# A change to a kernel

A Trainium2 kernel in Tile for eight cores. Each change is traced through the code before it is run; then its result is given, and at the end why.

## The inputs

From the reference program:

~~~python
D_MODEL = 2048
BATCH = 1
SEQ = 256
DEPTH = 1
F32 = jnp.float32
CHUNK = 64
N_META = 16
N_MIXERS = 3
CONV_WIDTH = 31
MLA_HEADS = D_MODEL // 128
MLA_Q_LORA = D_MODEL // 4
MLA_KV_LORA = D_MODEL // 8
MLA_NOPE = 128
MLA_ROPE = 64
MLA_V = 128
ROPE_THETA = 10000.0
Q_BLOCK = 128
HGRN_HEAD_DIM = 128
HGRN_HEADS = D_MODEL // HGRN_HEAD_DIM
HGRN_BLOCK = 16
N_EXPERTS = 32
N_GROUPS = 4
EXPERTS_PER_GROUP = N_EXPERTS // N_GROUPS
TOP_K = 2
EXPERT_FF = D_MODEL // 4
MOE_BLOCK = 256
DEEPNORM_ALPHA = (2 * DEPTH) ** 0.25
DEEPNORM_BETA = (8 * DEPTH) ** -0.25
N_CONV_LAYERS = len(range(0, DEPTH, N_MIXERS))
N_MLA_LAYERS = len(range(1, DEPTH, N_MIXERS))
N_HGRN_LAYERS = len(range(2, DEPTH, N_MIXERS))
LN_EPS = 1e-5
RMS_EPS = 1e-6
kernel_name = 'hybrid_chunk_causal_conv_mla_hgrn2_moe'
~~~

The reference program's inputs, by name, type and shape, before any split over the cores:

~~~text
x: bfloat16 [1, 256, 2048]
meta_tokens: bfloat16 [16, 2048]
ln_mix_g: bfloat16 [1, 2048]
ln_mix_b: bfloat16 [1, 2048]
ln_ffn_g: bfloat16 [1, 2048]
ln_ffn_b: bfloat16 [1, 2048]
conv_pw1_w: bfloat16 [1, 2048, 4096]
conv_pw1_b: bfloat16 [1, 4096]
conv_dw_w: bfloat16 [1, 31, 2048]
conv_dw_b: bfloat16 [1, 2048]
conv_ln_g: bfloat16 [1, 2048]
conv_ln_b: bfloat16 [1, 2048]
conv_pw2_w: bfloat16 [1, 2048, 2048]
conv_pw2_b: bfloat16 [1, 2048]
mla_wdq: bfloat16 [0, 2048, 512]
mla_q_norm_g: bfloat16 [0, 512]
mla_wuq: bfloat16 [0, 512, 3072]
mla_wdkv: bfloat16 [0, 2048, 320]
mla_kv_norm_g: bfloat16 [0, 256]
mla_wukv: bfloat16 [0, 256, 4096]
mla_wo: bfloat16 [0, 2048, 2048]
hgrn_w_in: bfloat16 [0, 2048, 8192]
hgrn_lb_logits: bfloat16 [1, 2048]
hgrn_norm_g: bfloat16 [0, 128]
hgrn_wo: bfloat16 [0, 2048, 2048]
router_w: bfloat16 [2048, 32]
router_b: bfloat16 [32]
moe_w_gate: bfloat16 [1, 32, 2048, 512]
moe_w_up: bfloat16 [1, 32, 2048, 512]
moe_w_down: bfloat16 [1, 32, 512, 2048]
~~~

## The kernel

This version passes the check below.

~~~python
import contextlib
from concourse import bass, mybir
from concourse.replica_groups import PhysicalAddress, get_dma_mask_from_physical, logical_to_physical_core_id
BF = mybir.dt.bfloat16
F32 = mybir.dt.float32
AF = mybir.ActivationFunctionType
ALU = mybir.AluOpType
AX = mybir.AxisListType
CORES = ("core_a", "core_b", "hbm")
D = 2048
T = 256
L = 272
NM = 16
KT = 16
W = 31
FF = 512
C = 64
ALPHA = 2.0 ** 0.25
LN_EPS = 1e-5
NA = 31
NB = 28
HOLD = 82
class Bump:
    def __init__(self, pool):
        self.pool, self.at = pool, 0
    def tile(self, shape, dtype, name):
        n = 2 if dtype == BF else 4
        for x in shape[1:]:
            n *= x
        t = self.pool.tile(shape, dtype, name=name, offset=self.at)
        self.at += -(-n // 32) * 32
        return t
def input_shard_spec():
    return {
        "conv_dw_w": (None, None, CORES),
        "conv_dw_b": (None, CORES),
        "conv_ln_g": (None, CORES),
        "conv_ln_b": (None, CORES),
        "conv_pw2_w": (None, None, CORES),
        "conv_pw2_b": (None, CORES),
        "moe_w_gate": (None, CORES, None, None),
        "moe_w_up": (None, CORES, None, None),
        "moe_w_down": (None, CORES, None, None),
    }
def kernel(tc, ins, outs):
    nc = tc.nc
    V, S, G, PE, SP = nc.vector, nc.scalar, nc.gpsimd, nc.tensor, nc.sync
    out = outs[0]
    with (
        tc.sbuf_pool(name="keep", bufs=1) as keep,
        tc.sbuf_pool(name="wa", bufs=NA) as wa,
        tc.sbuf_pool(name="moe", bufs=2) as moe,
        tc.sbuf_pool(name="spare", bufs=4) as spare,
        tc.psum_pool(name="ps", bufs=8) as psum,
        contextlib.ExitStack() as outer,
    ):
        def ps(name, shape=(128, 512), dt=F32):
            return psum.tile(list(shape), dt, tag="ps", name=name)
        every0 = keep.tile([128, 8, 4], F32, name="every0")
        ex1 = keep.tile([128, 4096], BF, name="ex1")
        ex2 = keep.tile([128, 4096], BF, name="ex2")
        every2 = keep.tile([128, 8, 2, 34], F32, name="every2")
        every1 = ex1[:].rearrange("p (r c t) -> p r c t", r=8, c=2)
        everyh = [ex2[:, t * 2048:(t + 1) * 2048].rearrange("p (r f) -> p r f", r=8) for t in range(2)]
        every3 = ex2[:].rearrange("p (h r f) -> p h r f", h=2, r=8)
        cst = keep.tile([128, 104], F32, name="cst")
        identb = keep.tile([128, 128], BF, name="identb")
        identf = keep.tile([128, 128], F32, name="identf")
        onesb = keep.tile([128, 128], BF, name="onesb")
        mhalf = keep.tile([128, 2], F32, name="mhalf")
        upper = keep.tile([128, 128], BF, name="upper")
        iota_s = keep.tile([128, C], F32, name="iota_s")
        iota8 = keep.tile([128, 8], F32, name="iota8")
        red = keep.tile([128, 2, 32], BF, name="red")
        own = keep.tile([128, 2, 32], BF, name="own")
        quad = keep.tile([128, 128], F32, name="quad")
        epsr = keep.tile([1, 130], F32, name="epsr")
        bsel = keep.tile([4, 128], BF, name="bsel")
        lnv = keep.tile([128, 4, 512], BF, name="lnv")
        gcon = keep.tile([128, 32], F32, name="gcon")
        bcon = keep.tile([128, 32], F32, name="bcon")
        rbias = keep.tile([128, 32], BF, name="rbias")
        msf = keep.tile([128, 2, 34], F32, name="msf")
        sgt = keep.tile([128, 2, 2, 128], BF, name="sgt")
        G.memset(identf[:], 0.0)
        G.affine_select(out=identf[:], in_=identf[:], compare_op=ALU.not_equal, fill=1.0, base=0,
                        pattern=[[-1, 128]], channel_multiplier=1)
        V.tensor_copy(identb[:], identf[:])
        V.memset(onesb[:], 1.0)
        wide = keep.tile([128, 512], BF, name="wide")
        V.memset(wide[:], 0.0)
        G.memset(mhalf[:], -0.5)
        with tc.collective(
            replica_groups=[list(range(8))],
            shared_outs=[every0[:], ex1[:], ex2[:], every2[:]],
            sems=12,
        ) as cc:
            def send(i, dst, src, acq=None, **kw):
                inc = cc.remote_dma_broadcast_einops(dst, src, remote_sem=cc.sems[i], **kw)
                cc.wait_inc(cc.sems[i], inc, acquire=[acq if acq is not None else dst])
            slot_no, hold = [0], []
            def chunks(srcs):
                i = slot_no[0] % (NA + NB)
                first = slot_no[0] < NA + NB
                slot_no[0] += 1
                wt = (wa if i < NA else wb).tile([128, 2, 512], BF, tag="w", name=f"w{slot_no[0]}")
                if first:
                    for h in range(2):
                        load = SP.dma_start(out=wt[:, h], in_=srcs[h * 128:(h + 1) * 128, :])
                        if 2 * i + h == HOLD:
                            tc.add_manual_dep(load.ins, hold[0].ins.name, mybir.DependencyInfo(
                                mybir.DependencyClass.Sync, mybir.DependencyReason.DATA), reason="lets the sends pass")
                elif srcs.shape[1] == 512:
                    SP.dma_start(out=wt[:], in_=srcs.rearrange("(h p) f -> p h f", p=128))
                else:
                    SP.dma_start(out=wt[:].rearrange("p h f -> p (h f)").rearrange("p (k f) -> p k f", f=256),
                                 in_=srcs.rearrange("(k p) f -> p k f", p=128))
                return wt
            if True:
                cl = outer.enter_context(tc.sbuf_pool(name="cl", bufs=1))
                conv, late = Bump(cl), Bump(cl)
                early_cm = tc.sbuf_pool(name="early", bufs=1)
                early = early_cm.__enter__()
                xin = early.tile([128, 2, D], BF, name="xin")
                meta = early.tile([NM, D], BF, name="meta")
                w1 = early.tile([128, KT, 2, 256], BF, name="w1")
                w2 = conv.tile([128, KT, 256], BF, name="w2")
                sm = early.tile([68, 128], BF, name="sm")
                sm2 = early.tile([36, 128], BF, name="sm2")
                rw = conv.tile([128, KT, 32], BF, name="rw")
                gb2 = conv.tile([128, 2, KT], BF, name="gb2")
                rwo = conv.tile([128, 2, 32], BF, name="rwo")
                vec4 = conv.tile([4, 4, 512], BF, name="vec4")
                hres = conv.tile([128, 2, T], F32, name="hres")
                msh = conv.tile([128, 2, T], BF, name="msh")
                grw = conv.tile([128, 2, 32], F32, name="grw")
                xres = conv.tile([128, 2, T], BF, name="xres")
                b2 = conv.tile([128, T], BF, name="b2")
                for c in range(2):
                    S.dma_start(out=sm[c * 31:(c + 1) * 31, :], in_=ins["conv_dw_w"][0, :, c * 128:(c + 1) * 128])
                S.dma_start(out=xin[:, 0], in_=ins["x"][0, 0:128, :])
                S.dma_start(out=xin[:, 1], in_=ins["x"][0, 128:256, :])
                pid = SP.partition_id()
                for ag in range(2):
                    SP.dma_start(out=sm[62 + 2 * ag:64 + 2 * ag, :],
                                 in_=ins["conv_pw1_b"][0, bass.ds(pid * 256 + ag * D, 256)].rearrange("(c p) -> c p", p=128))
                SP.dma_start(out=sm[66:68, :], in_=ins["conv_dw_b"][0, :].rearrange("(c p) -> c p", p=128))
                SP.dma_start(out=meta[:], in_=ins["meta_tokens"][:, :])
                G.dma_start(out=sm2[0:2, :], in_=ins["conv_ln_g"][0, :].rearrange("(c p) -> c p", p=128))
                G.dma_start(out=sm2[2:4, :], in_=ins["conv_ln_b"][0, :].rearrange("(c p) -> c p", p=128))
                G.dma_start(out=sm2[4:20, :], in_=ins["ln_mix_g"][0, :].rearrange("(c p) -> c p", p=128))
                G.dma_start(out=sm2[20:36, :], in_=ins["ln_mix_b"][0, :].rearrange("(c p) -> c p", p=128))
                for kk in range(4):
                    for ag in range(2):
                        SP.dma_start(
                            out=w1[:, kk * 4:(kk + 1) * 4, ag, :],
                            in_=ins["conv_pw1_w"][0, kk * 512:(kk + 1) * 512, bass.ds(pid * 256 + ag * D, 256)].rearrange(
                                "(k p) f -> p k f", p=128),
                        )
                    if kk == 1:
                        SP.dma_start(out=b2[:], in_=ins["conv_pw2_b"][0, :].partition_broadcast(128))
                        SP.dma_start(out=rwo[:], in_=ins["router_w"][bass.ds(pid * 256, 256), :].rearrange(
                            "(c p) e -> p c e", p=128))
                for kk in range(4):
                    SP.dma_start(out=w2[:, kk * 4:(kk + 1) * 4],
                                 in_=ins["conv_pw2_w"][0, kk * 512:(kk + 1) * 512, :].rearrange("(k p) f -> p k f", p=128))
                    if kk < 2:
                        SP.dma_start(
                            out=xres[:, kk],
                            in_=ins["x"][0, :, bass.ds(pid * 256, 256)].rearrange("(s t p) f -> t s p f", t=2, p=16)[kk])
                    elif kk == 2:
                        SP.dma_start(out=rbias[:], in_=ins["router_b"][:].partition_broadcast(128))
                G.memset(upper[:], 0.0)
                G.affine_select(out=upper[:], in_=upper[:], compare_op=ALU.is_gt, fill=1.0, base=1,
                                pattern=[[-1, 128]], channel_multiplier=1)
                G.iota(iota_s[:], pattern=[[1, C]], base=0, channel_multiplier=0, allow_small_or_imprecise_dtypes=True)
                G.iota(iota8[:], pattern=[[1, 8]], base=0, channel_multiplier=0, allow_small_or_imprecise_dtypes=True)
                G.memset(bsel[:], 1.0)
                G.affine_select(out=bsel[:], in_=bsel[:], compare_op=ALU.is_ge, fill=0.0, base=0,
                                pattern=[[1, 128]], channel_multiplier=-32)
                G.affine_select(out=bsel[:], in_=bsel[:], compare_op=ALU.is_ge, fill=0.0, base=31,
                                pattern=[[-1, 128]], channel_multiplier=32)
                G.dma_start(out=rw[:], in_=ins["router_w"][:, :].rearrange("(p k) e -> p k e", k=KT))
                G.dma_start(out=gb2[:, 0], in_=ins["ln_mix_g"][0, :].rearrange("(p k) -> p k", k=KT))
                G.dma_start(out=gb2[:, 1], in_=ins["ln_mix_b"][0, :].rearrange("(p k) -> p k", k=KT))
                for i, n in enumerate(["ln_mix_g", "ln_mix_b", "ln_ffn_g", "ln_ffn_b"]):
                    G.dma_start(out=vec4[:, i, :], in_=ins[n][0, :].rearrange("(b f) -> b f", f=512))
                pwarm = ps("pwarm")
                sgd = early.tile([128, 1], F32, name="sgd")
                S.activation(sgd[:], mhalf[:, 0:1], AF.Sigmoid)
                for i in range(6):
                    PE.matmul(pwarm[:], lhsT=onesb[:], rhs=wide[:], start=True, stop=True)
                xT = early.tile([128, KT, L], BF, name="xT")
                for g0 in range(0, KT, 3):
                    n = min(3, KT - g0)
                    tp = ps(f"tp{g0}", (128, 3, L), BF)
                    for i in range(n):
                        k = g0 + i
                        cs = slice(k * 128, (k + 1) * 128)
                        PE.transpose(tp[:, i, 16:144], xin[:, 0, cs], identb[:])
                        PE.transpose(tp[:, i, 144:272], xin[:, 1, cs], identb[:])
                        PE.transpose(tp[:, i, 0:16], meta[:, cs], identb[0:16, 0:16])
                    if (g0 // 3) % 2 == 0:
                        V.tensor_copy(xT[:, g0:g0 + n, :], tp[:, 0:n, :])
                    else:
                        S.copy(xT[:, g0:g0 + n, :], tp[:, 0:n, :])
                    if g0 == 3:
                        tps = ps("tps", (128, 68), BF)
                        PE.transpose(tps[:], sm[:], identb[0:68, 0:68])
                        V.tensor_copy(cst[:, 0:68], tps[:])
                dg = early.tile([128, 2 * W, 128], BF, name="dg")
                for j in range(2 * W):
                    dj, sj = dg[:, j, :], cst[:, j:j + 1]
                    if j % 8 in (2, 6):
                        G.tensor_scalar(out=dj, in0=identb[:], scalar1=sj, scalar2=None, op0=ALU.mult)
                    elif j % 8 in (0, 4):
                        S.activation(dj, identb[:], AF.Copy, scale=sj)
                    else:
                        V.tensor_scalar(out=dj, in0=identb[:], scalar1=sj, scalar2=None, op0=ALU.mult)
                u = early.tile([128, 2, 14 + L], BF, name="u")
                G.memset(u[:, :, 0:14], 0.0)
                p1 = [[ps(f"p1_{ag}{c}", (128, L)) for c in range(2)] for ag in range(2)]
                lag = 5
                for kk in range(KT + lag):
                    for c, k in ((0, kk), (1, kk - lag)):
                        if 0 <= k < KT:
                            for ag in range(2):
                                PE.matmul(p1[ag][c][:], lhsT=w1[:, k, ag, c * 128:(c + 1) * 128], rhs=xT[:, k, :],
                                          start=(k == 0), stop=(k == KT - 1))
                sg = early.tile([128, 2, L], F32, name="sg")
                for c in range(2):
                    S.activation(sg[:, c], p1[1][c][:], AF.Sigmoid, bias=cst[:, 64 + c:65 + c])
                    V.scalar_tensor_tensor(out=u[:, c, 14:14 + L], in0=p1[0][c][:], scalar=cst[:, 62 + c:63 + c],
                                           in1=sg[:, c], op0=ALU.add, op1=ALU.mult)
                tps2 = ps("tps2", (128, 36), BF)
                PE.transpose(tps2[:], sm2[:], identb[0:36, 0:36])
                V.tensor_copy(cst[:, 68:104], tps2[:])
                v = conv.tile([128, 2, T], F32, name="v")
                vv = conv.tile([128, 2, 2, T], BF, name="vv")
                pst = ps("pst", (128, 2, 2))
                for c in range(2):
                    pc = ps(f"pc{c}", (128, T))
                    for j in range(W):
                        PE.matmul(pc[:], lhsT=dg[:, c * W + j, :], rhs=u[:, c, j:j + T], start=(j == 0), stop=(j == W - 1))
                    S.activation(vv[:, c, 1], pc[:], AF.Square, bias=cst[:, 66 + c:67 + c])
                    V.tensor_scalar(out=v[:, c], in0=pc[:], scalar1=cst[:, 66 + c:67 + c], scalar2=None, op0=ALU.add)
                    V.tensor_copy(vv[:, c, 0], v[:, c])
                    for q in (1, 0):
                        for t in range(2):
                            PE.matmul(pst[:, q, t:t + 1], lhsT=vv[:, c, q, t * 128:(t + 1) * 128], rhs=onesb[:, 0:1],
                                      start=(c == 0 and q == 1 and t == 0), stop=(c == 1), skip_group_check=True)
                early_cm.__exit__(None, None, None)
                wb = outer.enter_context(tc.sbuf_pool(name="wb", bufs=NB, reuse_waits="tile"))
                srow = conv.tile([128, 4], F32, name="srow")
                V.tensor_copy(srow[:], pst[:].rearrange("p q t -> p (q t)"))
                send(0, every0[:], srow[:], repeat="R p f -> S p R f")
                css = conv.tile([128, 4], F32, name="css")
                order = tc.manual_schedule(engines={mybir.EngineType.PE, mybir.EngineType.DVE})
                order.__enter__()
                V.tensor_reduce(out=css[:], in_=every0[:].rearrange("p r f -> p f r"), axis=AX.X, op=ALU.add)
                cs = conv.tile([128, 2, 2], F32, name="cs")
                cv = conv.tile([128, 2], F32, name="cv")
                V.tensor_scalar(out=cs[:, 0], in0=css[:, 0:2], scalar1=1.0 / D, scalar2=None, op0=ALU.mult)
                V.tensor_tensor(out=cv[:], in0=css[:, 0:2], in1=css[:, 0:2], op=ALU.mult)
                V.scalar_tensor_tensor(out=cv[:], in0=css[:, 2:4], scalar=float(D), in1=cv[:], op0=ALU.mult, op1=ALU.subtract)
                V.tensor_scalar(out=cv[:], in0=cv[:], scalar1=1.0 / D / D, scalar2=LN_EPS, op0=ALU.mult, op1=ALU.add)
                G.tensor_tensor(out=cs[:, 1], in0=cv[:], in1=mhalf[:], op=ALU.pow)
                pbb = ps("pbb", (128, 2, T))
                for q in range(2):
                    for t in range(2):
                        PE.matmul(pbb[:, q, t * 128:(t + 1) * 128], lhsT=cs[:, q, t:t + 1].to_broadcast([128, 128]),
                                  rhs=identf[:], start=(q == 0 and t == 0), stop=True, skip_group_check=True)
                dlt = conv.tile([128, 2, T], F32, name="dlt")
                for c in range(2):
                    V.tensor_tensor(out=dlt[:, c], in0=v[:, c], in1=pbb[:, 0], op=ALU.subtract)
                for c in range(2):
                    V.tensor_tensor(out=dlt[:, c], in0=dlt[:, c], in1=pbb[:, 1], op=ALU.mult)
                act = conv.tile([128, 2, T], BF, name="act")
                sg2 = conv.tile([128, 2, T], F32, name="sg2")
                for c in range(2):
                    gsc, bsc = cst[:, 68 + c:69 + c], cst[:, 70 + c:71 + c]
                    S.activation(sg2[:, c], dlt[:, c], AF.Sigmoid, bias=bsc, scale=gsc)
                    V.tensor_scalar(out=dlt[:, c], in0=dlt[:, c], scalar1=gsc, scalar2=bsc, op0=ALU.mult, op1=ALU.add)
                for c in range(2):
                    V.tensor_tensor(out=act[:, c].rearrange("q (t s p) -> q s t p", t=2, p=16),
                                    in0=dlt[:, c].rearrange("q (s t p) -> q s t p", t=2, p=16),
                                    in1=sg2[:, c].rearrange("q (s t p) -> q s t p", t=2, p=16), op=ALU.mult)
                order.__exit__(None, None, None)
                send(1, every1[:], act[:], repeat="R p c t -> S p R c t")
                for i in range(12):
                    PE.matmul(pwarm[:], lhsT=act[:, 0, 0:128], rhs=wide[:], start=True, stop=True)
                for t in range(2):
                    V.scalar_tensor_tensor(out=hres[:, t], in0=xres[:, t], scalar=ALPHA, in1=b2[:], op0=ALU.mult, op1=ALU.add)
                pidv = V.partition_id()
                gmix = cst[:, 72:88]
                gown = conv.tile([128, 2], F32, name="gown")
                V.tensor_copy(gown[:], cst[:, bass.ds(pidv * 2 + 72, 2)])
                for c in range(2):
                    V.tensor_scalar(out=grw[:, c], in0=rwo[:, c], scalar1=gown[:, c:c + 1], scalar2=None, op0=ALU.mult)
                pg = ps("pgcon", (128, 2, 32))
                for i in range(2):
                    for k in range(KT):
                        PE.matmul(pg[:, i], lhsT=gb2[:, i, k:k + 1].to_broadcast([128, 128]), rhs=rw[:, k, :],
                                  start=(k == 0), stop=(k == KT - 1))
                V.tensor_copy(gcon[:], pg[:, 0])
                V.tensor_copy(bcon[:], pg[:, 1])
                for c in range(2):
                    V.scalar_tensor_tensor(out=grw[:, c], in0=gcon[:], scalar=-1.0 / D, in1=grw[:, c], op0=ALU.mult, op1=ALU.add)
                V.memset(red[:], 0.0)
                V.memset(own[:], 0.0)
                red16 = conv.tile([128, 16], F32, name="red16")
                V.tensor_reduce(out=red16[:], in_=identf[:].rearrange("m (r p) -> m p r", p=16), axis=AX.X, op=ALU.add)
                for t in range(2):
                    V.tensor_copy(red[:, t, t * 16:(t + 1) * 16], red16[:])
                    V.tensor_copy(own[:, t, t * 16:(t + 1) * 16], identb[:, bass.ds(pidv * 16, 16)])
                q32 = conv.tile([128, 32], F32, name="q32")
                V.tensor_reduce(out=q32[:], in_=identf[:].rearrange("m (b j) -> m j b", j=32), axis=AX.X, op=ALU.add)
                V.tensor_scalar(out=quad[:].rearrange("m (b j) -> m b j", j=32),
                                in0=q32[:].unsqueeze(1).to_broadcast([128, 4, 32]), scalar1=0.25, scalar2=None, op0=ALU.mult)
                V.memset(epsr[:, 0:128], 1.0)
                V.memset(epsr[:, 128:129], 0.0)
                V.memset(epsr[:, 129:130], LN_EPS)
                for i in range(4):
                    pl = ps(f"plnv{i}")
                    PE.matmul(pl[:], lhsT=bsel[:], rhs=vec4[:, i, :], start=True, stop=True)
                    S.copy(lnv[:, i], pl[:])
                hp = conv.tile([128, 2, T], F32, name="hp")
                hsq = conv.tile([128, 2, T], F32, name="hsq")
                pms, phs = [], []
                for t in range(2):
                    pm = ps(f"pm{t}", (128, T))
                    for k in range(KT):
                        lh = every1[:, k // 2, k % 2, t * 128:(t + 1) * 128]
                        PE.matmul(pm[:], lhsT=lh, rhs=w2[:, k, :], start=(k == 0), stop=(k == KT - 1))
                    pms.append(pm)
                for t in range(2):
                    pm = pms[t]
                    V.scalar_tensor_tensor(out=hp[:, t], in0=pm[:], scalar=1.0, in1=hres[:, t], op0=ALU.mult, op1=ALU.add,
                                           accum_out=msf[:, t, 0:1])
                    S.activation(hsq[:, t], hp[:, t], AF.Square, accum_out=msf[:, t, 1:2])
                    V.tensor_copy(msh[:, t], hp[:, t])
                    send(2 + t, everyh[t][:], msh[:, t], repeat="R p f -> S p R f")
                    ph = ps(f"ph{t}", (128, 2, 128))
                    for c in range(2):
                        PE.transpose(ph[:, c], hp[:, t, c * 128:(c + 1) * 128], identf[:])
                    phs.append(ph)
                for t in range(2):
                    ph = phs[t]
                    hT = conv.tile([128, 2, 128], F32, name=f"hT{t}")
                    S.copy(hT[:], ph[:])
                    pl = ps(f"plog{t}", (128, 32))
                    for c in range(2):
                        PE.matmul(pl[:], lhsT=hT[:, c], rhs=grw[:, c], start=(c == 0), stop=(c == 1))
                    stat_copy = V.tensor_copy(msf[:, t, 2:34], pl[:])
                hold.append(stat_copy)
                send(4, every2[:], msf[:], repeat="R p t f -> S p R t f")
            if True:
                z = late.tile([128, 2, D], BF, name="z")
                xt = late.tile([128, KT, 4 * C], BF, name="xt")
                order = tc.manual_schedule(engines={mybir.EngineType.DVE})
                order.__enter__()
                sst = late.tile([128, 2, 2], F32, name="sst")
                raw = late.tile([128, 2, 32], F32, name="raw")
                V.tensor_reduce(out=sst[:], in_=every2[:, :, :, 0:2].rearrange("p r t f -> p t f r"), axis=AX.X, op=ALU.add)
                rstd = late.tile([128, 2], F32, name="rstd")
                tm = late.tile([128, 2], F32, name="tm")
                nmr = late.tile([128, 2], F32, name="nmr")
                V.tensor_tensor(out=tm[:], in0=sst[:, :, 0], in1=sst[:, :, 0], op=ALU.mult)
                V.scalar_tensor_tensor(out=tm[:], in0=sst[:, :, 1], scalar=float(D), in1=tm[:], op0=ALU.mult, op1=ALU.subtract)
                V.tensor_scalar(out=tm[:], in0=tm[:], scalar1=1.0 / D / D, scalar2=LN_EPS, op0=ALU.mult, op1=ALU.add)
                G.tensor_tensor(out=rstd[:], in0=tm[:], in1=mhalf[:], op=ALU.pow)
                wk = late.tile([128, 128], BF, name="wk")
                S.activation(wk[:], wide[:, 0:128], AF.Copy, scale=sst[:, 0, 0:1])
                V.tensor_reduce(out=raw[:], in_=every2[:, :, :, 2:34].rearrange("p r t f -> p t f r"), axis=AX.X, op=ALU.add)
                lg = late.tile([128, 2, 32], F32, name="lg")
                sc = late.tile([128, 2, 4, 8], F32, name="sc")
                sel = late.tile([128, 2, 4, 8], F32, name="sel")
                oh1 = late.tile([128, 2, 4, 8], F32, name="oh1")
                oh2 = late.tile([128, 2, 4, 8], F32, name="oh2")
                m8 = late.tile([128, 2, 4, 8], F32, name="m8")
                i8 = late.tile([128, 2, 4, 8], mybir.dt.uint32, name="i8")
                ovf = ex2[:].rearrange("p (t c) -> p t c", t=2)
                gs = late.tile([128, 2, 8], F32, name="gs")
                g8 = late.tile([128, 2, 8], F32, name="g8")
                gi = late.tile([128, 2, 8], mybir.dt.uint32, name="gi")
                goh = late.tile([128, 2, 4], F32, name="goh")
                gmx = late.tile([128, 2], F32, name="gmx")
                G.memset(gs[:], -1e30)
                for t in range(2):
                    V.scalar_tensor_tensor(out=lg[:, t], in0=raw[:, t], scalar=rstd[:, t:t + 1], in1=bcon[:], op0=ALU.mult,
                                           op1=ALU.add)
                V.scalar_tensor_tensor(out=nmr[:], in0=sst[:, :, 0], scalar=-1.0 / D, in1=rstd[:], op0=ALU.mult, op1=ALU.mult)
                S.activation(sc[:].rearrange("p t g e -> p t (g e)"), lg[:], AF.Sigmoid)
                V.tensor_tensor(out=sel[:].rearrange("p t g e -> p t (g e)"), in0=sc[:].rearrange("p t g e -> p t (g e)"),
                                in1=rbias[:].unsqueeze(1).to_broadcast([128, 2, 32]), op=ALU.add)
                for t in range(2):
                    S.activation(z[:, t], everyh[t][:].rearrange("p r f -> p (r f)"), AF.Identity, bias=nmr[:, t:t + 1],
                                 scale=rstd[:, t:t + 1])
                G.memset(ovf, 0.0)
                def b8(a):
                    return a.unsqueeze(3).to_broadcast([128, 2, 4, 8])
                for t in range(2):
                    for g in range(4):
                        V.max(out=m8[:, t, g], in_=sel[:, t, g])
                V.tensor_tensor(out=gs[:, :, 0:4], in0=m8[:, :, :, 0], in1=m8[:, :, :, 1], op=ALU.add)
                for t in range(2):
                    for g in range(4):
                        V.max_index(out=i8[:, t, g], in_max=m8[:, t, g], in_values=sel[:, t, g])
                    V.max(out=g8[:, t], in_=gs[:, t])
                for t in range(2):
                    V.max_index(out=gi[:, t], in_max=g8[:, t], in_values=gs[:, t])
                order.__exit__(None, None, None)
                iota8b = iota8[:].unsqueeze(1).unsqueeze(1).to_broadcast([128, 2, 4, 8])
                V.tensor_tensor(out=oh1[:], in0=iota8b, in1=b8(i8[:, :, :, 0]), op=ALU.is_equal)
                V.tensor_tensor(out=oh2[:], in0=iota8b, in1=b8(i8[:, :, :, 1]), op=ALU.is_equal)
                V.tensor_tensor(out=goh[:], in0=iota8[:, 0:4].unsqueeze(1).to_broadcast([128, 2, 4]),
                                in1=gi[:, :, 0:1].to_broadcast([128, 2, 4]), op=ALU.is_equal)
                V.tensor_tensor(out=oh1[:], in0=oh1[:], in1=oh2[:], op=ALU.add)
                V.tensor_tensor(out=oh1[:], in0=oh1[:], in1=b8(goh[:]), op=ALU.mult)
                V.tensor_tensor(out=sc[:], in0=sc[:], in1=oh1[:], op=ALU.mult)
                V.tensor_reduce(out=gmx[:], in_=sc[:].rearrange("p t g e -> p t (g e)"), axis=AX.X, op=ALU.add)
                V.reciprocal(gmx[:], gmx[:])
                ml = late.tile([128, 2, 4], BF, name="ml")
                gl = late.tile([128, 2, 4], F32, name="gl")
                V.tensor_copy(ml[:], oh1[:].rearrange("p t g e -> p t (g e)")[:, :, bass.ds(pidv * 4, 4)])
                V.tensor_tensor(out=gl[:], in0=sc[:].rearrange("p t g e -> p t (g e)")[:, :, bass.ds(pidv * 4, 4)],
                                in1=gmx[:].unsqueeze(2).to_broadcast([128, 2, 4]), op=ALU.mult)
                pp = ps("ppos", (128, 2, 4))
                PE.matmul(pp[:], lhsT=upper[:], rhs=ml[:], start=True, stop=False, skip_group_check=True)
                PE.matmul(pp[:, 1], lhsT=onesb[:], rhs=ml[:, 0], start=False, stop=True, skip_group_check=True)
                pcnt = ps("pcnt", (1, 4))
                cnt = late.tile([1, 8], mybir.dt.int32, name="cnt")
                for t in range(2):
                    PE.matmul(pcnt[:], lhsT=onesb[:, 0:1], rhs=ml[:, t], start=(t == 0), stop=(t == 1))
                pos = late.tile([128, 2, 4], F32, name="pos")
                V.tensor_scalar(out=pos[:], in0=ml[:], scalar1=-1000.0, scalar2=1000.0, op0=ALU.mult, op1=ALU.add)
                V.tensor_tensor(out=pos[:], in0=pos[:], in1=pp[:], op=ALU.add)
                selm = late.tile([128, 2, 4, C], BF, name="selm")
                sgm = late.tile([128, 2, 4, C], BF, name="sgm")
                for t in range(2):
                    V.tensor_tensor(out=selm[:, t], in0=iota_s[:].unsqueeze(1).to_broadcast([128, 4, C]),
                                    in1=pos[:, t].unsqueeze(2).to_broadcast([128, 4, C]), op=ALU.is_equal)
                with tc.manual_schedule(engines={mybir.EngineType.PE, mybir.EngineType.SP}):
                    def gather(k):
                        px = ps(f"px{k}", (128, 4 * C))
                        for t in range(2):
                            PE.matmul(px[:], lhsT=z[:, t, k * 128:(k + 1) * 128], rhs=selm[:, t], start=(t == 0), stop=(t == 1))
                        if k % 2 == 0:
                            V.tensor_scalar(out=xt[:, k], in0=px[:], scalar1=cst[:, 72 + k:73 + k], scalar2=cst[:, 88 + k:89 + k],
                                            op0=ALU.mult, op1=ALU.add)
                        else:
                            S.activation(xt[:, k], px[:], AF.Identity, bias=cst[:, 88 + k:89 + k], scale=cst[:, 72 + k:73 + k])
                    base = late.tile([128, 512], F32, name="base")
                    bh = late.tile([128, 512], BF, name="bh")
                    bl = late.tile([128, 512], BF, name="bl")
                    def own_rows():
                        pz = ps("pz")
                        for b in range(4):
                            for t in range(2):
                                PE.matmul(pz[b * 32:(b + 1) * 32, :], lhsT=own[:, t, :], rhs=z[:, t, b * 512:(b + 1) * 512],
                                          start=(t == 0), stop=(t == 1), tile_position=(0, 32 * b))
                        V.tensor_tensor(out=base[:], in0=pz[:], in1=lnv[:, 0], op=ALU.mult)
                        V.tensor_tensor(out=base[:], in0=base[:], in1=lnv[:, 1], op=ALU.add)
                        V.tensor_scalar(out=base[:], in0=base[:], scalar1=ALPHA, scalar2=None, op0=ALU.mult)
                        S.copy(bh[:], base[:])
                        V.tensor_tensor(out=bl[:], in0=base[:], in1=bh[:], op=ALU.subtract)
                    def one_more(e):
                        pd = [ps(f"pd{j}", (128, 2, T)) for j in range(4)]
                        for j in range(4):
                            PE.matmul(pd[j][:].rearrange("p g t -> p (g t)"), lhsT=wide[:, 0:128], rhs=wide[:],
                                      start=True, stop=False, skip_group_check=True)
                        with tc.For_i(0, KT, 2) as k0:
                            for k in range(2):
                                xk = moe.tile([128, T], BF, tag="xk", name="xk")
                                V.tensor_copy(xk[:], xtf[:, bass.ds((k0 + k) * T, T)])
                                for gu, nm in enumerate(("moe_w_gate", "moe_w_up")):
                                    wt = spare.tile([128, 512], BF, tag="v", name=f"v{gu}")
                                    G.dma_start(out=wt[:], in_=ins[nm][0].rearrange("e d f -> (e d) f")[
                                        bass.ds(e * D + (k0 + k) * 128, 128), :])
                                    for j in range(4):
                                        PE.matmul(pd[j][:, gu], lhsT=wt[:, j * 128:(j + 1) * 128], rhs=xk[:],
                                                  start=False, stop=False, skip_group_check=True)
                        for j in range(4):
                            sgd = moe.tile([128, T], F32, tag="sgx", name="sgd")
                            S.activation(sgd[:], pd[j][:, 0], AF.Sigmoid)
                            V.tensor_tensor(out=sgd[:], in0=sgd[:], in1=pd[j][:, 0], op=ALU.mult)
                            V.tensor_tensor(out=hto[:, j], in0=sgd[:], in1=pd[j][:, 1], op=ALU.mult)
                        for t in range(2):
                            V.tensor_copy(gk[:, t:t + 1], go[:, t, bass.ds(e, 1)])
                        with tc.For_i(0, 4, 1) as b:
                            pd2 = [ps(f"po{t}") for t in range(2)]
                            for j in range(4):
                                wt = spare.tile([128, 512], BF, tag="v", name=f"u{j}")
                                G.dma_start(out=wt[:], in_=ins["moe_w_down"][0].rearrange("e f d -> (e f) d")[
                                    bass.ds(e * FF + j * 128, 128), bass.ds(b * 512, 512)])
                                for t in range(2):
                                    PE.matmul(pd2[t][:], lhsT=hto[:, j, t * 128:(t + 1) * 128], rhs=wt[:],
                                              start=(j == 0), stop=(j == 3))
                            for t in range(2):
                                oc = ovf[:, t, bass.ds(b * 512, 512)]
                                V.scalar_tensor_tensor(out=oc, in0=pd2[t][:], scalar=gk[:, t:t + 1], in1=oc,
                                                       op0=ALU.mult, op1=ALU.add)
                    go = late.tile([128, 2, 4], F32, name="go")
                    hto = late.tile([128, 4, T], BF, name="hto")
                    gk = late.tile([128, 2], F32, name="gk")
                    xtf = xt[:].rearrange("p k c -> p (k c)")
                    def overflow():
                        most = nc.values_load(cnt[:, 4:5], min_val=0, max_val=T,
                                              skip_runtime_bounds_check_because="a count of the 256 tokens")
                        with tc.If(most > C):
                            V.tensor_scalar(out=go[:], in0=pos[:], scalar1=float(C), scalar2=None, op0=ALU.is_ge)
                            V.tensor_scalar(out=pos[:], in0=pos[:], scalar1=float(T), scalar2=None, op0=ALU.is_le)
                            V.tensor_tensor(out=go[:], in0=go[:], in1=pos[:], op=ALU.mult)
                            V.tensor_tensor(out=go[:], in0=go[:], in1=gl[:], op=ALU.mult)
                            gmix2, bmix2 = cst[:, 72:88], cst[:, 88:104]
                            with tc.For_i(0, KT, 2) as k0:
                                for k in range(2):
                                    pa = ps("pa", (128, 2, 128), BF)
                                    for t in range(2):
                                        PE.transpose(pa[:, t], z[:, t, bass.ds((k0 + k) * 128, 128)], identb[:])
                                    V.tensor_copy(gk[:, 0:1], gmix2[:, bass.ds(k0 + k, 1)])
                                    V.tensor_copy(gk[:, 1:2], bmix2[:, bass.ds(k0 + k, 1)])
                                    V.tensor_scalar(out=xtf[:, bass.ds((k0 + k) * T, T)], in0=pa[:].rearrange("p t q -> p (t q)"),
                                                    scalar1=gk[:, 0:1], scalar2=gk[:, 1:2], op0=ALU.mult, op1=ALU.add)
                            with tc.For_i(0, 4, 1) as e:
                                V.tensor_copy(cnt[:, 6:7], cnt[:, bass.ds(e, 1)])
                                here = nc.values_load(cnt[:, 6:7], min_val=0, max_val=T,
                                                      skip_runtime_bounds_check_because="a count of the 256 tokens")
                                with tc.If(here > C):
                                    one_more(e)
                    def gate_slots():
                        pt = ps("psgt", (128, 2, 2, 128), BF)
                        for t in range(2):
                            V.tensor_tensor(out=sgm[:, t], in0=selm[:, t], in1=gl[:, t].unsqueeze(2).to_broadcast([128, 4, C]),
                                            op=ALU.mult)
                            for pr in range(2):
                                PE.transpose(pt[:, pr, t], sgm[:, t, 2 * pr:2 * pr + 2, :].rearrange("p e s -> p (e s)"), identb[:])
                        V.tensor_copy(sgt[:], pt[:])
                    hts = []
                    ahead = 3
                    for i in range(13):
                        PE.matmul(pwarm[:], lhsT=wk[:], rhs=wide[:], start=True, stop=True)
                    for e in range(4):
                        pe = ps(f"pe{e}", (128, 2, 4, C))
                        for k in range(-ahead if e == 0 else 0, KT):
                            if e == 0 and k + ahead < KT:
                                gather(k + ahead)
                            if k < 0:
                                continue
                            if k % 2 == 0:
                                wts = [chunks(ins[nm][0, e, k * 128:(k + 2) * 128, :]) for nm in ("moe_w_gate", "moe_w_up")]
                            for gu in range(2):
                                for j in range(4):
                                    PE.matmul(pe[:, gu, j], lhsT=wts[gu][:, k % 2, j * 128:(j + 1) * 128],
                                              rhs=xt[:, k, e * C:(e + 1) * C],
                                              start=(k == 0 and gu == 0 and j == 0), stop=(k == KT - 1), skip_group_check=True)
                        sgx = moe.tile([128, 4, C], F32, tag="sgx", name="sgx")
                        ht = late.tile([128, 4, C], BF, name=f"ht{e}")
                        S.activation(sgx[:], pe[:, 0], AF.Sigmoid)
                        V.tensor_tensor(out=sgx[:], in0=sgx[:], in1=pe[:, 0], op=ALU.mult)
                        V.tensor_tensor(out=ht[:], in0=sgx[:], in1=pe[:, 1], op=ALU.mult)
                        hts.append(ht)
                        if e == 0:
                            own_rows()
                        if e == 0:
                            V.tensor_copy(cnt[:, 0:4], pcnt[:])
                            V.tensor_reduce(out=cnt[:, 4:5], in_=cnt[:, 0:4], axis=AX.X, op=ALU.max)
                        if e == 1:
                            gate_slots()
                    overflow()
                    fin = ps("fin")
                    PE.matmul(fin[:], lhsT=identb[:], rhs=bh[:], start=True, stop=False, skip_group_check=True)
                    PE.matmul(fin[:], lhsT=identb[:], rhs=bl[:], start=False, stop=False, skip_group_check=True)
                    pf = ps("pf", (128, 2))
                    PE.matmul(pf[:], lhsT=epsr[:, 0:128], rhs=epsr[:, 128:130], start=True, stop=False, skip_group_check=True)
                    f = base
                    fbn = late.tile([128, 2, 6], F32, name="fbn")
                    fst = late.tile([128, 2], F32, name="fst")
                    def stats(h):
                        V.bn_stats(out=fbn[:, h], in_=fin[:, h * 256:(h + 1) * 256])
                        if h == 1:
                            V.bn_aggr(out=fst[:], in_=fbn[:].rearrange("p h s -> p (h s)"))
                            V.scalar_tensor_tensor(out=fst[:, 1:2], in0=fst[:, 0:1], scalar=fst[:, 0:1], in1=fst[:, 1:2],
                                                   op0=ALU.mult, op1=ALU.add)
                            PE.matmul(pf[:], lhsT=quad[:], rhs=fst[:], start=False, stop=True, skip_group_check=True)
                    blocks = ((0, 512), (512, 512), (1024, 512), (1536, 256), (1792, 256))
                    py, ys, pqs = {}, {}, {}
                    def down(i, pr):
                        c0, n = blocks[i]
                        m = 1024 // n
                        p = py[i, pr] = ps(f"py{i}{pr}", (128, n))
                        for k in range(0, 4, m):
                            for h in range(2):
                                e = 2 * pr + h
                                wt = chunks(ins["moe_w_down"][0, e, k * 128:(k + m) * 128, c0:c0 + n])
                                wt = wt[:].rearrange("p h f -> p (h f)")
                                for kk in range(m):
                                    PE.matmul(p[h * C:(h + 1) * C, :], lhsT=hts[e][:, k + kk, :],
                                              rhs=wt[:, kk * n:(kk + 1) * n], start=(k + kk == 0), stop=(k + kk == 3),
                                              tile_position=(0, h * C), skip_group_check=True)
                        y = ys[i, pr] = moe.tile([128, 512], BF, name=f"y{pr}")
                        S.copy(y[:, 0:n], p[:])
                    def combine(i, pr):
                        c0, n = blocks[i]
                        if pr == 0:
                            pqs[i] = [ps(f"pq{i}{t}", (128, n)) for t in range(2)]
                        last = i >= 3
                        for t in range(2):
                            if pr == 0 and last:
                                PE.matmul(pqs[i][t][:], lhsT=identb[:], rhs=ovf[:, t, c0:c0 + n], start=True, stop=False)
                            PE.matmul(pqs[i][t][:], lhsT=sgt[:, pr, t, :], rhs=ys[i, pr][:, 0:n],
                                      start=(pr == 0 and not last), stop=(pr == 1))
                        if pr == 1:
                            yp = late.tile([128, 2, n], BF, name=f"yp{i}")
                            if last:
                                S.copy(yp[:, 0], pqs[i][0][:])
                                V.tensor_copy(yp[:, 1], pqs[i][1][:])
                            else:
                                for t in range(2):
                                    V.tensor_tensor(out=yp[:, t], in0=pqs[i][t][:], in1=ovf[:, t, c0:c0 + n], op=ALU.add)
                            rcb = ex1[:, c0 * 2:(c0 + n) * 2].rearrange("p (t f) -> p t f", t=2)
                            send(5 + i, rcb, yp[:], rearrange="R (S p) t f -> S (R p) t f")
                    def reduce(i):
                        c0, n = blocks[i]
                        b, o0 = c0 // 512, c0 % 512
                        rcb = ex1[:, c0 * 2:(c0 + n) * 2].rearrange("p (t f) -> p t f", t=2)
                        for t in range(2):
                            PE.matmul(fin[b * 32:(b + 1) * 32, o0:o0 + n], lhsT=red[:, t, :], rhs=rcb[:, t, :], start=False,
                                      stop=(t == 1), tile_position=(0, 32 * b), skip_group_check=True)
                        if i >= 3:
                            stats(i - 3)
                    down(0, 0)
                    down(0, 1)
                    for i in range(5):
                        combine(i, 0)
                        if i < 4:
                            down(i + 1, 0)
                        if i == 3:
                            reduce(0)
                        combine(i, 1)
                        if i < 4:
                            if i == 3:
                                reduce(1)
                            down(i + 1, 1)
                        if i == 3:
                            reduce(2)
                    reduce(3)
                    reduce(4)
                fm = late.tile([128, 2], F32, name="fm")
                nv = late.tile([128, 1], F32, name="nv")
                fr = late.tile([128, 1], F32, name="fr")
                V.tensor_copy(fm[:], pf[:])
                V.scalar_tensor_tensor(out=nv[:], in0=fm[:, 0:1], scalar=fm[:, 0:1], in1=fm[:, 1:2], op0=ALU.mult,
                                       op1=ALU.subtract, reverse1=True)
                G.tensor_tensor(out=fr[:], in0=nv[:], in1=mhalf[:, 0:1], op=ALU.pow)
                V.scalar_tensor_tensor(out=f[:], in0=fin[:], scalar=fm[:, 0:1], in1=lnv[:, 2], op0=ALU.subtract, op1=ALU.mult)
                os = []
                for h in range(2):
                    cs = slice(h * 256, (h + 1) * 256)
                    o = late.tile([128, 256], BF, name=f"o{h}")
                    V.scalar_tensor_tensor(out=o[:], in0=f[:, cs], scalar=fr[:, 0:1], in1=lnv[:, 3, cs], op0=ALU.mult,
                                           op1=ALU.add)
                    os.append(o)
                for arm in tc.SwitchCoreId([mybir.EngineType.Pool]):
                    rank = arm.logical % 8
                    def phys(r):
                        return logical_to_physical_core_id(arm.logical - rank + r, arm.node_id_4)
                    to = PhysicalAddress.from_phys(phys(0))
                    for h in range(2):
                        cc.remote_dma(every3[:, h, rank, :], os[h][:], remote_sem=cc.sems[10 + h], pid=to.pnc,
                                      routing_id=to.rid, dma_engine_mask=get_dma_mask_from_physical(phys(rank), phys(0)))
                    if rank == 0:
                        total = sum(get_dma_mask_from_physical(phys(r), phys(0)).bit_count() for r in range(8))
                        for h in range(2):
                            cc.wait_inc(cc.sems[10 + h], total, acquire=[every3[:, h]])
                for h in range(2):
                    for b in range(4):
                        eng = SP if b % 2 == 0 else S
                        eng.dma_start(
                            out=out[0].rearrange("(s j) (b h f) -> h b j s f", j=32, h=2, f=256)[h, b],
                            in_=every3[b * 32:(b + 1) * 32, h],
                        )
~~~

## The check

Each version is built for the chip and then run in the instruction-level simulator with its race detector on. The run must end, and the outputs must be finite and agree with the reference within bounds. A version can fail by a data race, a semaphore race, a deadlock, NaN or inf, wrong values, a read of memory that it has not written, or a refusal by the build. The simulator fills memory that was never written with NaN and refuses most reads of bytes that still belong to an earlier tile. Tile gives a tile its slot at its first write; tiles of one tag take their slots in the order in which the code first writes them, while other ready work may be reordered; a deadlock over slots is found when the kernel is built.

## Change 1, to the kernel above

~~~diff
--- before.py
+++ after.py
@@ -567,7 +567,6 @@
                             V.tensor_reduce(out=cnt[:, 4:5], in_=cnt[:, 0:4], axis=AX.X, op=ALU.max)
                         if e == 1:
                             gate_slots()
-                    overflow()
                     fin = ps("fin")
                     PE.matmul(fin[:], lhsT=identb[:], rhs=bh[:], start=True, stop=False, skip_group_check=True)
                     PE.matmul(fin[:], lhsT=identb[:], rhs=bl[:], start=False, stop=False, skip_group_check=True)
@@ -630,22 +629,22 @@
                         if i >= 3:
                             stats(i - 3)
                     down(0, 0)
+                    overflow()
                     down(0, 1)
-                    for i in range(5):
-                        combine(i, 0)
-                        if i < 4:
-                            down(i + 1, 0)
-                        if i == 3:
-                            reduce(0)
-                        combine(i, 1)
-                        if i < 4:
-                            if i == 3:
-                                reduce(1)
-                            down(i + 1, 1)
-                        if i == 3:
-                            reduce(2)
-                    reduce(3)
-                    reduce(4)
+                    for i in range(1, 4):
+                        down(i, 0)
+                        down(i, 1)
+                        combine(i - 1, 0)
+                        combine(i - 1, 1)
+                    down(4, 0)
+                    combine(3, 0)
+                    combine(3, 1)
+                    combine(4, 0)
+                    down(4, 1)
+                    reduce(0)
+                    combine(4, 1)
+                    for i in range(1, 5):
+                        reduce(i)
                 fm = late.tile([128, 2], F32, name="fm")
                 nv = late.tile([128, 1], F32, name="nv")
                 fr = late.tile([128, 1], F32, name="fr")
~~~

### Trace

1. The hunks, in order.
   - Hunk 1 removes `overflow()` between the expert loop and `fin = ps("fin")`. It touches `cnt`, `pos`, `go`, `xt`, `hto`, `gk`, `ovf`, the tags "xk", "sgx" and "v", and the PSUM tiles `pa`, `pd0..3`, `po0..1`.
   - Hunk 2a calls `overflow()` between `down(0, 0)` and `down(0, 1)`, so after the opening matmuls of `fin` and `pf`.
   - Hunk 2b reorders `down`, `combine` and `reduce`. It touches `py`, `pq`, the `y` tiles, `yp`, the weight chunks, semaphores 5 to 9, `ex1` and `fin`.

2. Coverage of the new calls. The order is d00, overflow, d01; i=1: d10 d11 c00 c01; i=2: d20 d21 c10 c11; i=3: d30 d31 c20 c21; then d40, c30, c31, c40, d41, r0, c41, r1, r2, r3, r4. Every `down`, `combine` and `reduce` occurs once. `ys[4, 0]` is set by d40 before c40, and `ys[4, 1]` by d41 before c41. Each `pqs[i]` is made at pr == 0 before pr == 1 uses it. Dictionary lookups hold.

3. Does the weight ring shift? The `down` calls still run 00, 01, 10, 11 up to 41, so `chunks` is called in the same sequence. Gate and up take 4 × 8 × 2 = 64 chunks. Blocks of 512 take 4 per call (24 in all), blocks of 256 take 2 (8 in all), 96 in total. d00 takes numbers 64 to 67, so i = 5 to 8 in `wa`; the last is 95 − 59 = 36, in `wb`. Earlier holders, chunks 5 to 8, were read by expert 0 early on PE. SP now issues d00's four loads ahead of the If, but these wait only on reads already earlier in PE order. The `first` branch with `HOLD` is unaffected.

4. Can the `y` slots deadlock? The tile is `moe.tile([128, 512], BF, name=f"y{pr}")` with bufs=2.
   - If the tag is the name: y0 of i=2 needs y0 of i=0, read by c00, before d20 on PE. y0 of i=3 needs c10, before d30. y0 of i=4 needs c20, before d40. y1 follows likewise.
   - If the tag is the variable `y`, both pairs share two slots: the copy for d10 waits for c00, which comes after d10 and d11 on PE. PE does not need that copy to reach c00; it needs only banks. Live banks are then fin, pf, py10, py11, pq00, pq01: six of eight. c00 and c01 read y00 and y01, both already copied, and the copies proceed. At the end y40 waits for c30, which precedes c40.
   No cycle in either reading.

5. PSUM in the reordered tail. `fin` and `pf` hold two of eight banks. `pwarm` was last written by the 13 warming matmuls, so it is released. A `py` bank lives from its matmuls to `S.copy(y[:, 0:n], p[:])`; a `pq` pair lives from combine(i,0) to the `yp` operations of combine(i,1). Near the end, `pq40` and `pq41` stay open across d41: fin, pf, pq40, pq41, py41 is five, with perhaps pq30 and pq31 awaiting their copies, seven. Those copies wait on nothing later on PE. All first writes are PE's and PE is in manual order, so slot requests follow code order.

6. PSUM inside the moved `overflow()`. Before, `fin` and `pf` were not yet live; now they are. `pa` is one tile at a time in a loop body: 2 + 1, or 2 + 2 if both are alive. `one_more` holds `pd` at four: 2 + 4 = 6. The second loop takes `po0` and `po1`: 8 even if the four `pd` were still held, and their last readers (the `sgd` and `hto` lines) come before that loop. Does `py00` make it nine? It is released by `S.copy`, written before the If and needing nothing inside it; the `y0` slot for that copy is free, being the first. `pe3` is read by the expert 3 activation, `psgt` by `V.tensor_copy(sgt[:], pt[:])`; both releases precede. Eight of eight fits, with no bank to spare only under the pessimistic count.

7. Do accumulation groups suffer? `fin` opens with `start=True` over all 512 columns and 128 partitions, then waits across the If. The Trainium skill's PSUM page states that a `first_mm` clears only the bank of its output, and that 1- or 2-byte transposes clear their own bank's bits. `pa`, `pd` and `po` are other tiles, and each tile is padded to a bank, so `fin` and `pf` keep their bits. Later `reduce` matmuls with `start=False` add. In `py00` both halves have their own start and are complete before the If. `pq40` and `pq41` stay open across d41, whose starts go to another bank. This closes.

8. Data `overflow` overwrites or needs, now later.
   - `xtf` writes over `xt`: the expert matmuls reading `xt` all precede; d00 reads `hts` and weights, not `xt`.
   - `pos` is rewritten: `selm` was built long before, and `gate_slots` uses `selm` and `gl`.
   - `hto` is a separate tile from `hts`.
   - `ovf` is accumulated by V. Its first reader is c00's successor, `V.tensor_tensor(... in1=ovf ...)` in c01, after the If; blocks 3 and 4 read it on PE later still. `G.memset(ovf, 0.0)` precedes.
   - `cnt[:, 4:5]` is written at e == 0.
   - `moe` tag "sgx": four expert tiles, all read before.
   Nothing is read before it is written.

9. `late` is a bump allocator, so the order of `late.tile` calls fixes offsets. `go`, `hto`, `gk` are made where the function is defined, unchanged. `fbn`, `fst`, then yp0 to yp4 in ascending order, then `fm` and the rest: the same calls in the same order and sizes. The footprint is unchanged.

10. Sends and semaphores. `send(5 + i, ...)` fires in combine(i, 1), in order 5, 6, 7, 8, 9, once each, as every core does. Does reduce(0) now wait for something a core holds back? It needs send 5 of all cores, issued at c01. c41 comes after reduce(0) on PE, but send 5 of any core depends on no reduce. r1 to r4 follow c41, so all five sends precede them. No cross-core cycle. A core that takes the overflow branch only delays others; its If precedes all its sends 5 to 9.

11. Shared buffers. The `rcb` ranges of `ex1` are disjoint: columns 0–1023, 1024–2047, 2048–3071, 3072–3583, 3584–4095. `every1` occupied them earlier; any core's send 5 depends on `every2` from all cores, whose `msf` derives from the `pm` that read `every1`. Does a remote write of `every3` into `ex2` of the receiver meet its `ovf` reads? A sender's `o` needs the whole `fin`, hence reduce 0 to 4, hence the receiver's yp0 to yp4, which are made after its `ovf` reads. Ordered.

12. `stats` in reduce(3) and reduce(4) still runs h=0 then h=1, on columns 0–255 and 256–511 of each 32-row block. Blocks 3 and 4 are the columns of b=3; r1 and r2 precede r3, so columns of b=0 to 2 are complete at h=0. The `pf` matmul comes after h=1. V's reads of `fin` against PE's r4 writes are in one tile and are ordered by Tile, as PSUM bank rules require.

13. Weighing. The riskiest new access is the bank demand of `overflow()` with `fin` and `pf` open: 2 + 4 + 2 = 8, and the `pd` readers ahead of `tc.For_i(0, 4, 1) as b` keep it within bounds. The late `ovf` write is closed by combine following the If. The rest is a software pipeline with consistent dependencies. The forecast is a pass; the remaining doubt is builder behaviour around control flow with eight banks in use.

Verdict before the run: it passes the check (chance of passing: 86 in 100).

### Result

The version deadlocked.

~~~text
concourse.bass_interp.DeadlockException: Deadlock detected!
Tile pa_1664 (needed by I-1647, BassTileConditionalBlock from kernel.py::510) is waiting for a slot of tag 'ps' of pool 'ps' (bufs=8); only 2 of that tag's slots are held (by fin_1614, pf_1617), but this control-flow block can't start until as many are free as its body uses.
If the tiles on a line above must be live at the same time, raise bufs= for their tag or give some of them another tag.
Core 0, ins I-1797, InstDMACopy from kernel.py::114 deadlocked waiting for instruction I-1647, BassTileConditionalBlock from kernel.py::510 to start in instruction I-1797
Core 0, ins I-1798, InstMatmult from kernel.py::597 deadlocked waiting for instruction I-1797, InstDMACopy from kernel.py::114 to complete in instruction I-1798
Core 0, ins I-1798, InstMatmult from kernel.py::597 deadlocked waiting for instruction I-1647, BassTileConditionalBlock from kernel.py::510 to start in instruction I-1798
Core 0, ins I-1798, InstMatmult from kernel.py::597 deadlocked waiting for instruction I-1671, InstMatmult from kernel.py::520 to start in instruction I-1798
Core 0, ins I-1798, InstMatmult from kernel.py::597 deadlocked waiting for instruction I-1704, InstMatmult from kernel.py::470 to start in instruction I-1798
Core 0, ins I-1798, InstMatmult from kernel.py::597 deadlocked waiting for instruction I-1780, InstMatmult from kernel.py::497 to start in instruction I-1798
Core 0, ins I-1799, InstMatmult from kernel.py::597 deadlocked waiting for instruction I-1797, InstDMACopy from kernel.py::114 to complete in instruction I-1799
Core 0, ins I-1799, InstMatmult from kernel.py::597 deadlocked waiting for instruction I-1798, InstMatmult from kernel.py::597 to start in instruction I-1799
Core 0, ins I-1799, InstMatmult from kernel.py::597 deadlocked waiting for instruction I-1671, InstMatmult from kernel.py::520 to start in instruction I-1799
[cut]
~~~

## Trying a fix

The message names `pa_1664`, needed by the conditional block of `overflow()`: `fin_1614` and `pf_1617` hold 2 of 8 "ps" slots, so 6 are free, but the block starts only when as many are free as its body uses. By the printed lines the body uses at least 7: `pa`, four `pd`, `po0` and `po1`; 8 if the two traced `pa` count separately. Step 6 let tiles of the body reuse each other's banks. Both tiles live until the `reduce` calls after the If, so the block never starts, and the load at line 114 waits behind it. The added `overflow()` after the opening matmuls set this off. The list is cut. The repair tried here opens `fin` and `pf` after the If; that keeps the new place of `overflow()` and the new pipeline order.

~~~diff
--- before.py
+++ after.py
@@ -568,9 +568,4 @@
                         if e == 1:
                             gate_slots()
-                    fin = ps("fin")
-                    PE.matmul(fin[:], lhsT=identb[:], rhs=bh[:], start=True, stop=False, skip_group_check=True)
-                    PE.matmul(fin[:], lhsT=identb[:], rhs=bl[:], start=False, stop=False, skip_group_check=True)
-                    pf = ps("pf", (128, 2))
-                    PE.matmul(pf[:], lhsT=epsr[:, 0:128], rhs=epsr[:, 128:130], start=True, stop=False, skip_group_check=True)
                     f = base
                     fbn = late.tile([128, 2, 6], F32, name="fbn")
@@ -631,4 +626,9 @@
                     down(0, 0)
                     overflow()
+                    fin = ps("fin")
+                    PE.matmul(fin[:], lhsT=identb[:], rhs=bh[:], start=True, stop=False, skip_group_check=True)
+                    PE.matmul(fin[:], lhsT=identb[:], rhs=bl[:], start=False, stop=False, skip_group_check=True)
+                    pf = ps("pf", (128, 2))
+                    PE.matmul(pf[:], lhsT=epsr[:, 0:128], rhs=epsr[:, 128:130], start=True, stop=False, skip_group_check=True)
                     down(0, 1)
                     for i in range(1, 4):
~~~

With both openings moved, `py00` is the only new tile before the If, and its `S.copy` frees it without needing the block, so all eight slots can become free. The functions read `fin` and `pf` only when `reduce` calls them, and the If leaves `bh` and `bl` alone. Afterwards `fin`, `pf`, two `py` and two `pq` make six, with perhaps an earlier `pq` pair awaiting its `yp` operations. A second fault in the reordered tail is the remaining risk, and it looks small. Chance of passing: 88 in 100.

The patched version passed the check.

The run confirms that the block starts once `fin` and `pf` open after it; the patched version was not run on a chip. Whether the two `pa` count separately stays open. The patch cures the fault for the check and keeps the new order, giving up only the opening of `fin` and `pf` ahead of the If. "Both tiles live until the `reduce` calls": both live longer, to `V.tensor_copy(fm[:], pf[:])` and the subtraction that reads `fin`.

## Why change 1 failed

The rule comes from the message: a control-flow block "can't start until as many are free as its body uses". The last readers of `fin` and `pf` need the reduces, which follow the block in the manual PE order, so the block waits for slots whose release waits for the block. In the earlier kernel `overflow()` ran before either tile took a slot.

On a chip. The build stops while the instructions are being ordered, so no program exists and nothing reaches a chip.

The trace in hindsight. Step 6 went wrong, and step 13 rested its pass on it. It counted peak liveness: "`pa` is one tile at a time in a loop body", then 2 + 4 + 2 = 8, "Eight of eight fits". That took for granted that banks freed inside the If could serve the body's later tiles. The block starts as one unit and has to be counted as a whole: even with `pa` counted once, `fin` and `pf` make the sum 9 against 8, which the printed calls showed. The step also never asked what releases `fin` and `pf`: only instructions after the block.

Step 5 checked slot order in PE's sequence alone and did not treat the block as a requester. The counts of steps 4 and 5 for the plain tail are consistent with the pass of the patched version, which keeps that tail.

To carry over. When a control-flow block such as a `tc.If` comes after the first write of tiles that outlive it, add the tiles of the shared tag that its body requests, those of nested blocks included, to the slots still held, and compare with `bufs`. A tile requested again in an unrolled Python loop may count each time, so the larger count is the safe one. Then check whether the holders are released only by instructions after the block.
